# A change to a kernel

A Trainium2 kernel in raw Bass. Each change is traced through the code before it is run; then its result is given, and at the end why.

## The inputs

From the reference program:

~~~python
D_MODEL = 1024
BATCH = 1
SEQ = 1024
DEPTH = 2
DEC_BATCH = 8
DEC_SEQ = 16
PAST_LEN = 512
CHUNK = 64
N_MIXERS = 2
N_A = (DEPTH + 1) // 2
N_B = DEPTH // 2
A_HEADS = 16
A_KV_HEADS = 4
A_HEAD_DIM = D_MODEL // A_HEADS
A_GROUP = A_HEADS // A_KV_HEADS
IDX_HEADS = 8
IDX_DIM = 64
TOPK_MAX = 256
Q_BLOCK = 128
A_SPLITS = [A_HEADS * A_HEAD_DIM, A_KV_HEADS * A_HEAD_DIM, A_KV_HEADS * A_HEAD_DIM,
            IDX_HEADS * IDX_DIM, IDX_DIM, IDX_HEADS]
A_IN = sum(A_SPLITS)
GLA_HEADS = 4
GLA_DK = D_MODEL // 2 // GLA_HEADS
GLA_DV = D_MODEL // GLA_HEADS
GLA_RANK = 16
GLA_TAU = 16.0
GLA_CHUNK = 64
B_SPLITS = [GLA_HEADS * GLA_DK, GLA_HEADS * GLA_DK, GLA_HEADS * GLA_DV, D_MODEL, GLA_RANK]
B_IN = sum(B_SPLITS)
D_FF = 4 * D_MODEL
EPS = 1e-6
kernel_name = 'dsa_gla_streaming_encoder_step'
_drawn_inputs = setup_inputs
def setup_inputs(seed: int = 0) -> dict:
    key = jax.random.key(seed)
    ks = jax.random.split(key, 20)
    f32 = jnp.float32
    nrm = lambda k, shp, s: jax.random.normal(k, shp, f32) * s
    return {
        'x_prompt': nrm(ks[0], (BATCH, SEQ, D_MODEL), 1.0),
        'x_sample': nrm(ks[1], (DEC_BATCH, DEC_SEQ, D_MODEL), 1.0),
        'cache_k': nrm(ks[2], (N_A, DEC_BATCH, PAST_LEN, A_KV_HEADS, A_HEAD_DIM), 1.0),
        'cache_v': nrm(ks[3], (N_A, DEC_BATCH, PAST_LEN, A_KV_HEADS, A_HEAD_DIM), 1.0),
        'cache_kidx': nrm(ks[4], (N_A, DEC_BATCH, PAST_LEN, IDX_DIM), 1.0),
        'state_gla': nrm(ks[5], (N_B, DEC_BATCH, GLA_HEADS, GLA_DK, GLA_DV), 1.0),
        'norm_mix': 1.0 + nrm(ks[6], (DEPTH, D_MODEL), 0.01),
        'norm_ffn': 1.0 + nrm(ks[7], (DEPTH, D_MODEL), 0.01),
        'norm_final': 1.0 + nrm(ks[8], (D_MODEL,), 0.01),
        'a_w_in': nrm(ks[9], (N_A, D_MODEL, A_IN), D_MODEL ** -0.5),
        'a_w_o': nrm(ks[10], (N_A, A_HEADS * A_HEAD_DIM, D_MODEL), (A_HEADS * A_HEAD_DIM) ** -0.5),
        'b_w_in': nrm(ks[11], (N_B, D_MODEL, B_IN), D_MODEL ** -0.5),
        'b_w_a2': nrm(ks[12], (N_B, GLA_RANK, GLA_HEADS * GLA_DK), GLA_RANK ** -0.5),
        'b_b_a': nrm(ks[13], (N_B, GLA_HEADS * GLA_DK), 0.1),
        'b_norm': 1.0 + nrm(ks[14], (N_B, GLA_DV), 0.01),
        'b_w_o': nrm(ks[15], (N_B, GLA_HEADS * GLA_DV, D_MODEL), (GLA_HEADS * GLA_DV) ** -0.5),
        'ffn_w_up': nrm(ks[16], (DEPTH, D_MODEL, D_FF), D_MODEL ** -0.5),
        'ffn_w_down': nrm(ks[17], (DEPTH, D_FF, D_MODEL), D_FF ** -0.5),
    }
def setup_inputs(seed=0):
    import zlib
    import numpy as np
    out = dict(_drawn_inputs(seed))
    spreads = {}
    factors = {}
    for name, (base, spread) in spreads.items():
        noise = np.random.default_rng([zlib.crc32(name.encode()), seed]).standard_normal(out[name].shape)
        drawn = base * np.exp(spread * noise) if base else spread * noise
        out[name] = __import__('jax').numpy.asarray(drawn.astype(out[name].dtype))
    for name, factor in factors.items():
        out[name] = (out[name] * factor).astype(out[name].dtype)
    return out
~~~

## The kernel

This version passes the check below. Parts that the changes do not touch are left out, as marked.

~~~python
from contextlib import ExitStack
import numpy as np
import concourse.bass as bass
from concourse import mybir
F32 = mybir.dt.float32
F32R = mybir.dt.float32r
U32 = mybir.dt.uint32
BF16 = mybir.dt.bfloat16
F16 = mybir.dt.float16
ACT = mybir.ActivationFunctionType
ALU = mybir.AluOpType
AX = mybir.AxisListType
P = 128
D = 1024
KB = D // P
SEQ, DEC_B, DEC_T, PAST = 1024, 8, 16, 512
NT_P = SEQ // P
NT = NT_P + 1
TOK = NT * P
# ... lines 20 to 22 left out
HEADS, KVH, HD = 16, 4, 64
# ... lines 24 to 27 left out
GH, DK, DV, RANK = 4, 128, 256, 16
# ... lines 29 to 40 left out
class Block:
# ... lines 42 to 58 left out
    def sem(self, name):
        self.sems.append(self.nc.alloc_semaphore(f"{self.name}_{name}"))
        return self.sems[-1]
# ... lines 62 to 89 left out
class TokenStage:
# ... lines 91 to 101 left out
            self.psT = banks if banks is not None else b.ps(tag + "psT", [P, 2, 512])
# ... lines 103 to 148 left out
    def act_hi(self, e, t):
        for half in range(2):
            e.wait_ge(self.t_done, 2 * t + half + 1)
            e.activation(self.sh.xhi[:, 4 * half:4 * half + 4, self.cols(t)],
                         self.psT[:, (2 * t + half) % self.ring, :].rearrange("p (k c) -> p k c", k=4), ACT.Copy).then_inc(self.hi_done, 1)
# ... lines 154 to 179 left out
        for half in range(2):
# ... lines 181 to 191 left out
        for half in range(2):
# ... lines 193 to 205 left out
    def wait_ready(self, e, tiles):
        e.wait_ge(self.lo_done, 2 * tiles)
# ... lines 208 to 216 left out
class Gemm:
# ... lines 218 to 293 left out
    def act_first_hi(self, act, parts=(0, 1)):
        for r in parts:
            if not self.loaded:
                act.wait_ge(self.w0_in[r], 16)
            act.activation(self.sh.whi[self.first_part(r)], self.sh.raw[self.first_part(r)], ACT.Copy).then_inc(self.w0hi_done, 1)
# ... lines 299 to 315 left out
    def act_w_hi(self, act, ci):
# ... lines 317 to 322 left out
        act.activation(self.sh.whi[:, self.slot(ci), :, 0:M], self.sh.raw[:, self.slot(ci), :, 0:M], ACT.Copy).then_inc(self.whi_done, 1)
# ... lines 324 to 330 left out
    def sp_load_res(self, sp, u):
        if self.residual is not None:
            if u["i"] >= self.NB:
                sp.wait_ge(self.unit_out, u["i"] - self.NB + 1)
            c0 = u["c"] * self.cw
# ... lines 336 to 413 left out
    def act_evacuate(self, act, u):
# ... lines 415 to 417 left out
        act.activation(self.stage[0:m, s, 0:n], self.acc[0:m, u["i"] % self.NA, 0:n], ACT.Copy, scale=scale).then_inc(self.unit_out, 1)
# ... lines 419 to 424 left out
    def dve_evacuate(self, dve, u):
        self.wait_unit(dve, u)
        i, m, n, s = u["i"], u["m"], u["n"], u["i"] % self.NB
        rows = slice(0, m)
# ... lines 429 to 436 left out
        elif u["op"] == "silu":
            dve.wait_ge(self.sig_done, u["sig_before"] + 1)
            dve.tensor_tensor(self.stage[rows, s, 0:n], src, self.sig[rows, s, 0:n], ALU.mult).then_inc(self.unit_out, 1)
        elif u["op"] == "copy":
            dve.tensor_copy(self.stage[rows, s, 0:n], src).then_inc(self.unit_out, 1)
        else:
            dve.tensor_scalar(self.stage[rows, s, 0:n], src, u["op"], None, ALU.mult).then_inc(self.unit_out, 1)
class Wide(Gemm):
    KH = KB // 2
    def __init__(self, b, sh, groups, preset, slot0=0, h=None, residual=None, next_w=None, loaded=False, orders=None,
                 banks=None, begun=0, last_slot=None, there=0, split=0):
# ... lines 448 to 450 left out
    def steps(self, g, runs=(3, 3, 3)):
# ... lines 452 to 477 left out
    def act_w_hi(self, act, hi):
# ... lines 479 to 487 left out
        act.activation(self.whole(self.sh.whi, hi), self.whole(self.sh.raw, hi), ACT.Copy).then_inc(self.whi_done, 1)
# ... lines 489 to 527 left out
class Ranks:
    STEP = 32
# ... lines 530 to 547 left out
    def dve_evacuate(self, dve):
        dve.wait_ge(self.summed, 1)
        for g in range(NG):
            rows = slice(self.STEP * g, self.STEP * g + RANK)
            dve.tensor_copy(self.stage[rows, :], self.acc[rows, 0:GW]).then_inc(self.evacuated, 1)
# ... lines 553 to 558 left out
def out_phase(nc, name, sh, groups, residual, h, next_w, next_gamma, src_dram=None, loaded=False, order=None, there=(), banks=None,
              begun=0, last_stored=None):
    with Block(nc, name) as b:
        G = len(groups)
        gm = Wide(b, sh, groups, not loaded, h=h, residual=residual, next_w=next_w, loaded=loaded, orders={0: order} if order else None,
                  banks=banks, begun=begun, there=int(src_dram is None))
        st = None
        if src_dram is not None:
            st = TokenStage(b, sh, src_dram=src_dram, banks=b.ps("psT", [P, 4, 512]), order=order, there=there, last_stored=last_stored)
            b.sems.append(last_stored[0])
# ... lines 569 to 571 left out
        steps = [gm.steps(0, (3, 3, 3) if st else (4, 2, 3))] + [gm.steps(g) for g in range(1, G)]
# ... lines 573 to 668 left out
def gemm_phase(nc, name, sh, chunks, preset=False, slot0=0, src_dram=None, gamma=None, residual=None, h=None, next_w=None,
               next_gamma=None, spill=(), loaded=False, order=None, there=(), banks=None, pre=0, follow=None, last_stored=None, ident_table=None, keep=(), next_halves=(), ranks=None):
    with Block(nc, name) as b:
# ... lines 672 to 674 left out
        if src_dram is not None:
            st = TokenStage(b, sh, src_dram=src_dram, gamma=gamma, banks=b.ps("psT", [P, 4, 512]), order=order, there=there, last_stored=last_stored)
            if last_stored is not None:
                b.sems.append(last_stored[0])
# ... lines 679 to 854 left out
def mlp_phase(nc, name, sh, h, w_up, w_down, next_gamma, x_sums, next_w=None, y=None, banks=None, pre=0, s_hi=None):
# ... lines 856 to 864 left out
    S_END = DU * (NCH - 1)
# ... lines 866 to 888 left out
    with Block(nc, name) as b:
# ... lines 890 to 914 left out
        psT = b.ps("psT", [P, 2, 512])
# ... lines 916 to 932 left out
        tail = TokenStage(b, sh, src_sb=h, gamma=next_gamma, y=y, u=both_u, junk=B12u, g=B11u,
                          banks=psT, ready=lambda e, t: e.wait_ge(added, S_END + N1 + 2 * (t + 1)))
# ... lines 935 to 966 left out
        with b.program() as block:
# ... lines 968 to 1038 left out
            def _(act):
                def up_weights(f):
                    act.wait_ge(up_in, 16)
                    act.wait_ge(up_done, AFTER[f - 2] - pre)
                    act.activation(up_half(up_hi, f % 2), up_half(up_raw, f % 2), ACT.Copy).then_inc(up_hi_done, 1)
# ... lines 1044 to 1051 left out
                def s1_hi(q):
                    m = X_PIECES.index(("S1", q))
                    act.wait_ge(x_step, X_RAW[m])
                    act.activation(xs[:, 0, q, :], x_raw[m % XR], ACT.Copy).then_inc(s1_hi_done, 1)
                def x_hi(i, what, half, land):
# ... lines 1057 to 1060 left out
                    act.activation(x_to(0, half), x_half(land), ACT.Copy).then_inc(x_hi_done, 1)
                def sample(i, f, n):
                    act.wait_ge(squared, n)
                    act.activation(s_hi[:, f, :], hid[:, f, SEQ:TOK], ACT.Copy).then_inc(s_hi_done, 1)
                def weights(dst, src):
                    act.activation(dst, src, ACT.Copy).then_inc(w_hi_done, 1)
                def hidden(slot, src, at=h_mid):
                    act.activation(at[0][slot], src, ACT.Copy).then_inc(h_hi_done, 1)
# ... lines 1069 to 1088 left out
                def up_products(i, last):
# ... lines 1090 to 1094 left out
                    for u in range(4):
                        act.wait_ge(up_done, units(i) + (u + 1))
                        act.activation(cols_of(C12, u), bank_a[u], ACT.Copy).then_inc(copied, 1)
# ... lines 1098 to 1189 left out
                if next_w is not None:
                    act.wait_ge(up_in, 32)
                    act.wait_ge(dn_done, S_END + NT)
                    act.activation(up_hi[:, first_k, :], up_raw[:, first_k, :], ACT.Copy).then_inc(up_hi_done, 1)
# ... lines 1194 to 1197 left out
                if next_w is not None:
                    act.activation(up_hi[:, second_k, :], up_raw[:, second_k, :], ACT.Copy).then_inc(up_hi_done, 1)
# ... lines 1200 to 1777 left out
def project_and_score_phase(nc, name, sh, chunks, slot0, qiT, wt, score, cache_ki, ki_new, same_frame, s_bias, found,
                            k_new, cache_k, qT, pre_k, pre_nk, pre_q, q_blocks, pre_k1, banks, oT, last_stored, last_at):
    L_S, PB, CR = PAST + DEC_T, PAST // P, 3
    GH4, PAIRS = HEADS // KVH, KVH // 2
# ... lines 1782 to 1784 left out
    with Block(nc, name) as b:
        gm = Gemm(b, sh, chunks, True, slot0, acc_ring=2, orders={len(chunks) - 1: (2, 0, 1)}, banks=banks, pre=2,
# ... lines 1787 to 1811 left out
        w_done, turned, ki_hi_done, ki_lo_done = b.sem("w_done"), b.sem("turned"), b.sem("ki_hi_done"), b.sem("ki_lo_done")
        dots_done, relu_done, scored, filled = b.sem("dots_done"), b.sem("relu_done"), b.sem("scored"), b.sem("filled")
        FIRST = 4
# ... lines 1815 to 1821 stand in the diff
        s_rounds = list(range(S_ROUNDS))
        pe_time = dve_time = 0.0
        PE_COST = {"s_new": 0.2, "s_turn": 0.5, "s_dots": 1.0}
        items = [(t, ih) for t in CHOICE for ih in range(IH)]
        before_bits = IH * (1 + max(NUMBER[t] for t in SEARCHED))
        def index():
# ... lines 1828 to 1831 left out
            plan.append(("index", t, ih))
            return took + 0.11 * (t + 1), 0.16 * (t + 1) + 0.1
        def add_sums():
            took = 0.0
            while to_add:
                plan.append(("s_add", to_add.pop(0)[0], 0))
                took += 1.0
                if plan[-1][1] == DEC_B - 1:
                    plan.append(("s_score", 0, 0))
            return took
        def unit():
            u = units.pop(0)
            plan.append(("unit", u, 0))
            took = (2.9 if u["form"] == "N" else 4.2) + add_sums()
            if steps:
                plan.extend(steps[0])
                to_add.extend([x[1], 0] for x in steps[0] if x[0] == "s_dots")
                took += sum(PE_COST.get(x[0], 0.0) for x in steps.pop(0))
            return took
        def a_round():
            if not steps and not to_add and s_rounds:
                plan.append(("s_round", s_rounds.pop(0), 0))
# ... lines 1854 to 1903 left out
        with b.program() as block:
            @block.sync
            def _(sp):
# ... lines 1907 to 1918 left out
                def load_ki(x):
                    if x >= CR:
                        sp.wait_ge(dots_done, slot_no["s_turn", x - CR, 0] + 1)
# ... lines 1922 to 1939 left out
                def load_early_keys():
                    sp.wait_ge(dots_done, slot_no["s_turn", 5, 0] + 1)
                    wait_stored(gm.of[0][NT_P])
                    sp.dma_start(pre_nk[:, 2 * PB * ID:3 * PB * ID], k_new).then_inc(early_in, 16)
                    sp.wait_ge(turned, 2)
# ... lines 1945 to 1995 left out
            def _(pe):
                for r in range(2):
# ... lines 1998 to 2000 left out
                    mm.then_inc(turned, 1)
# ... lines 2002 to 2009 left out
                for kind, t, ih in plan:
# ... lines 2011 to 2034 left out
                    elif kind == "s_dots":
                        if t == 0:
                            pe.wait_ge(qi_in, 16 * IH)
                        pe.wait_ge(relu_done, slot_no["s_turn", t, 0] + 1)
# ... lines 2039 to 2053 left out
            def _(act):
                def q_hi(x):
# ... lines 2056 to 2058 left out
                    act.activation(q_split[:, x % 2, :, :], q_in[:, x % 2, :, :], ACT.Copy).then_inc(q_hi_done, 1)
                for u in gm.units[:gm.pre]:
                    gm.act_evacuate(act, u)
                for r in range(2):
                    act.wait_ge(turned, r + 1)
                    act.activation(ki_hi[:, r * 512:(r + 1) * 512], slot[:, r, 0, :], ACT.Copy).then_inc(ki_hi_done, 1)
# ... lines 2065 to 2077 left out
                for kind, t, ih in plan:
# ... lines 2079 to 2098 left out
                    elif kind == "s_new":
                        act.activation(nkiT[:, :], src[0:ID, 0, 0:P], ACT.Copy).then_inc(relu_done, 1)
                    elif kind == "s_turn":
                        if t >= 2:
                            act.wait_ge(dots_done, slot_no["s_dots", t - 2, 0] + 1)
                        act.activation(ckiT[:, t % 2, :], src[0:ID, 0, :], ACT.Copy).then_inc(relu_done, 1)
# ... lines 2105 to 2173 left out
ATT_ORDER = [NT_P, 7, 6, 5, 4, 1, 3, 0, 2]
def attention_phase(nc, name, ident, qT, k_out, v_out, score, cache_k, cache_v, k_new, v_new, s_bias, o, found, begun,
                    pre_k, pre_nk, pre_q, q_blocks, pre_k1, spare_w, spare_x, next_w, oT_tile, q_stored, ot_last, last_stored):
    SAMPLE, ORDER = NT_P, ATT_ORDER
    PROMPT = [t for t in ORDER if t != SAMPLE]
    GH4 = HEADS // KVH
    PAIRS, PB, L_S = KVH // 2, PAST // P, PAST + DEC_T
    assert DEC_B * PAIRS == HEADS
    SR = 3
    N = NT * HEADS
    tile_at = lambda n: ORDER[n // HEADS]
    start_of = {t: HEADS * i for i, t in enumerate(ORDER)}
    prompt_no = {t: i for i, t in enumerate(PROMPT)}
    length = lambda n: L_S if tile_at(n) == SAMPLE else (tile_at(n) + 1) * P
    stream = lambda n: ((n - start_of[SAMPLE]) // PAIRS, n % PAIRS)
# ... lines 2189 to 2196 stand in the diff
        pair, y = quad((n - HEADS) // GH4)
# ... lines 2198 to 2213 stand in the diff
    def outs(g):
        first = start_of[SAMPLE] // GH4
        return g + max(0, min(g - first, HEADS // GH4))
    STORES = lambda t: PAIRS * 2 * GH4 if t == SAMPLE else 1
    def stored_before(i):
        return 16 * sum(STORES(ORDER[j]) for j in range(i % 2, i, 2))
    left = [t for t in CHOICE if t not in SEARCHED for _ in range(rounds_of(t) - begun.get(t, 0))]
    late = [t for t in CHOICE if t in left]
    PARTS = {}
    for i, t in enumerate(SEARCHED):
        for part in range(Found.PARTS):
            PARTS[(1, 2, 4, 7, 10)[part] if i == 0 else HEADS + 2 * part] = (i, part)
    rounds_at = []
    for n in range(N):
        now = [left.pop(0)] if left and n >= 3 and n not in PARTS else []
        assert not left or n < start_of[left[0]] - 1
        rounds_at.append(now)
    assert not left
    with Block(nc, name) as b:
        ch, fo = Choice(b, score, begun), Found(b, score, found)
        kin = b.sb("k_in", [P, NT_P, KVH, HD])
# ... lines 2235 to 2237 left out
        q_in = TwoSlots(*(tile[:, :].rearrange("p (h n) -> p h n", h=HEADS) for tile in (spare_w, spare_x)))
        q_split = b.sb("q_split", [P, 2, HEADS, P], F32R)
        q_s, q_new = q_blocks[:, :].rearrange("p (a b n) -> p a b n", a=PAIRS, b=DEC_B), pre_q[:, 0:PAIRS * GH4 * P].rearrange("p (a g n) -> p a g n", a=PAIRS, g=GH4)
        PR = 2 * SR + 2
        probs_T = b.sb("probs_T", [P, PR, SEQ])
        ck_of = lambda s: ck[:, (s - 2) % SR, :, :] if s >= 2 else (ck0, ck1)[s]
        ck, cv = (probs_T[:, i * SR:(i + 1) * SR, :].rearrange("p s (k c) -> p s k c", k=PB) for i in range(2))
        oT = oT_tile[:, :].rearrange("p (q c) -> p q c", q=2)
        b.sems.append(q_stored[0])
# ... lines 2247 to 2254 left out
        nm = b.sb("neg_max", [P, 4])
        den, rden = b.sb("den", [P, 4, GH4]), b.sb("rden", [P, 2, GH4])
        ot = TwoSlots(ot_last[:, :], b.sb("o_tile", [P, D]))
        slot = b.ps("slot", [P, 2, 2, 512])
        psT = b.ps("psT", [P, 2, 512])
        pv = b.ps("pv", [P, 2, 512])
        k_loaded, v_loaded = b.sem("k_loaded"), b.sem("v_loaded")
        q_loaded = [b.sem("q_loaded0"), b.sem("q_loaded1")]
        next_in = b.sem("next_in")
        ck_in, cv_in = ([b.sem(f"{what}_in{i}") for i in range(SR)] for what in ("ck", "cv"))
        q_hi_done, q_lo_done = b.sem("q_hi_done"), b.sem("q_lo_done")
        qs_done, k_doubled, k_lo_done, new_v_in = b.sem("qs_done"), b.sem("k_doubled"), b.sem("k_lo_done"), b.sem("new_v_in")
        opened = b.sem("opened")
        qk_done, masked, exp_done = b.sem("qk_done"), b.sem("masked"), b.sem("exp_done")
        turned, turned_out, pv_done = b.sem("turned"), b.sem("turned_out"), b.sem("pv_done")
# ... lines 2270 to 2275 stand in the diff
                def load_q(x):
                    t = PROMPT[x]
                    if x == 0:
# ... lines 2279 to 2295 left out
                last_of = lambda s: start_of[SAMPLE] + (s + 1) * PAIRS - 1
                def load_keys(s):
                    if s >= SR + 2:
                        sp.wait_ge(turned, key_bank[last_of(s - SR)] + 1)
                    sp.dma_start(ck_of(s), cache_k[s].rearrange("(k p) c -> p k c", p=P)).then_inc(ck_in[s % SR], 16)
                def load_values(s):
# ... lines 2302 to 2314 stand in the diff
                load_values(3)
                load_keys(5)
                load_q(1)
                load_values(4)
                load_keys(6)
                load_values(5)
                load_keys(7)
                load_values(6)
                sp.dma_start(vin[:, :, :], v_out.rearrange("(t p) c -> p t c", p=P)).then_inc(v_loaded, 16)
                load_values(7)
                for i, t in enumerate(ORDER):
                    if t != SAMPLE and prompt_no[t] + 2 < NT_P:
# ... lines 2327 to 2330 left out
                    if t != SAMPLE:
                        sp.dma_start(o[t * P:(t + 1) * P, :], ot[:, i % 2, :]).then_inc(o_stored[i % 2], 16)
                        continue
                    rows = o[SEQ:TOK, :].rearrange("(s t) (a c) -> a t s c", t=DEC_T, a=PAIRS)
                    for r in range(2):
                        for g in range(GH4):
                            p0, c0 = r * HD + g * DEC_T, (r * GH4 + g) * HD
                            tile = ot[p0:p0 + DEC_T, i % 2, :].rearrange("p (s a d) -> p s a d", a=PAIRS, d=HD)
                            for a in range(PAIRS):
                                sp.dma_start(rows[a][:, :, c0:c0 + HD], tile[:, :, a, :]).then_inc(o_stored[i % 2], 16)
# ... lines 2341 to 2343 left out
            def _(pool):
                pool.memset(open_[:, :, :], 0.0).then_inc(opened, 1)
                pool.memset(none[:, :], 0.0).then_inc(opened, 1)
                pool.wait_ge(opened, 2)
# ... lines 2348 to 2355 stand in the diff
                        .then_inc(k_doubled, 1)
                pool.wait_ge(k_doubled, NT_P)
                for x in range(NT_P):
# ... lines 2359 to 2362 left out
            def _(pe):
                def bank_free(i):
                    if i >= 2:
                        pe.wait_ge(turned_out, i - 1)
                        if i - 2 in prep_at:
                            pe.wait_ge(k_lo_done, prep_at[i - 2] + 1)
                for pair in range(PAIRS):
                    mm = pe.transpose(psT[:, 0, pair * P:(pair + 1) * P], nk[:, pair * P:(pair + 1) * P], ident[:, :])
                mm.then_inc(turned, 1)
                def turn_prompt_keys(r):
# ... lines 2373 to 2375 left out
                    for v in range(KVH):
                        mm = pe.transpose(psT[:, i % 2, v * P:(v + 1) * P], twice[:, r % 2, v, :, :].rearrange("p r d -> p (r d)"), ident[:, :])
                    mm.then_inc(turned, 1)
                def turn_keys(n):
# ... lines 2380 to 2383 left out
                    for k in range(PB):
                        mm = pe.transpose(psT[:, i % 2, k * P:(k + 1) * P], ck_of(s)[:, k, pair * P:(pair + 1) * P],
                                          ident[:, :])
                    mm.then_inc(turned, 1)
                def logits(n):
                    t, L, hd = tile_at(n), length(n), n % HEADS
                    if n >= 2:
                        pe.wait_ge(masked, n - 1)
                    if t == SAMPLE:
                        s, pair = stream(n)
                        pe.wait_ge(turned_out, key_bank[n] + 1)
# ... lines 2395 to 2416 left out
                def turn(n):
                    pe.wait_ge(exp_done, n + 1)
                    for x, i in enumerate(bank_of[n]):
                        bank_free(i)
                        for j, c0 in enumerate(range(4 * x * P, min(4 * (x + 1) * P, length(n)), P)):
                            w = min(P, length(n) - c0)
                            mm = pe.transpose(psT[0:w, i % 2, j * P:(j + 1) * P], lg[:, n % LR, c0:c0 + w], ident[:, :])
                        mm.then_inc(turned, 1)
                def stream_values(n):
                    dst = pv[:, n // GH4 % 2, n % GH4 * P:(n % GH4 + 1) * P]
                    pe.wait_ge(turned_out, bank_of[n][-1] + 1)
                    if n >= 2 * GH4 and n % GH4 == 0:
                        pe.wait_ge(o_done, outs(n // GH4 - 1))
                    s, pair = stream(n)
                    pe.wait_ge(cv_in[s % SR], 16 * (s // SR + 1))
                    if n == 0:
                        pe.wait_ge(new_v_in, 16)
                    for k in range(PB):
                        pe.matmul(dst, probs_T[:, probs_slot(n), k * P:(k + 1) * P],
                                  cv[:, s % SR, k, pair * P:(pair + 1) * P], start=(k == 0), stop=False)
                    pe.matmul(dst, probs_T[0:DEC_T, probs_slot(n), PAST:PAST + P], nv[:, s, pair * P:(pair + 1) * P],
                              start=False, stop=True).then_inc(pv_done, 1)
                def values(q, half):
                    n0, (pair, _) = quad_at(q), quad(q)
                    J = tile_at(n0) + 1
                    if half == 0:
                        pe.wait_ge(turned_out, bank_of[n0 + GH4 - 1][-1] + 1)
                        pe.wait_ge(o_done, outs(HEADS // GH4 + q - 1))
                        if q == 0:
                            pe.wait_ge(v_loaded, 16)
                    for j in range(J * half // 2, J * (half + 1) // 2):
                        for r in range(2):
                            v, s0 = 2 * pair + r, probs_slot(n0 + 2 * r)
                            mm = pe.matmul(pv[r * HD:(r + 1) * HD, q % 2, 0:2 * P], vin[:, j, v * HD:(v + 1) * HD],
                                           probs_T[:, s0:s0 + 2, j * P:(j + 1) * P], start=(j == 0), stop=(j == J - 1))
                    if half == 1:
                        mm.then_inc(values_done, 1)
# ... lines 2454 to 2458 left out
                for n in range(-1, N + 8):
                    if n + 1 in key_bank:
                        turn_keys(n + 1)
                    if n in PREP:
# ... lines 2463 to 2472 stand in the diff
                        turn_back(BACK_AT[n])
            @block.scalar
            def _(act):
                def q_hi(x):
                    act.wait_ge(q_loaded[x % 2], 32 * (x // 2 + 1))
                    if x >= 2:
                        act.wait_ge(qk_done, start_of[PROMPT[x - 2]] + HEADS)
                    act.activation(q_split[:, x % 2, :, :], q_in[:, x % 2, :, :], ACT.Copy).then_inc(q_hi_done, 1)
                act.wait_ge(turned, 1)
                act.activation(nkT[:, :, :], psT[:, 0, 0:PAIRS * P].rearrange("p (a n) -> p a n", n=P), ACT.Copy)\
                    .then_inc(turned_out, 1)
                for pair in range(PAIRS):
                    act.activation(q_s[0:HD, pair, :, 0:HD].rearrange("p b (g t) -> p g b t", t=DEC_T),
                                   q_new[0:HD, pair, :, :].rearrange("p g (b t) -> p g b t", t=DEC_T), ACT.Copy)\
                        .then_inc(qs_done, 1)
                def prompt_keys_hi(r):
                    i = prep_bank[r]
                    act.wait_ge(turned, i + 1)
                    act.activation(k_hi[:, :, r * P:(r + 1) * P], psT[:, i % 2, :].rearrange("p (v n) -> p v n", v=KVH),
                                   ACT.Copy).then_inc(turned_out, 1)
                def keys_out(n):
                    i = key_bank[n]
                    act.wait_ge(turned, i + 1)
                    if n >= 2:
                        act.wait_ge(qk_done, n - 1)
# ... lines 2498 to 2503 stand in the diff
                                act.wait_ge(pv_done, n - 1)
                        elif n < HEADS + 2 * GH4:
# ... lines 2506 to 2522 stand in the diff
                        prompt_keys_hi(PREP[n])
                    if n == 9:
# ... lines 2525 to 2532 stand in the diff
                        t, L = tile_at(n), length(n)
                        act.wait_ge(masked, n + 1)
                        if n >= 4 * GH4:
                            act.wait_ge(rden_done, n // GH4 - 3)
                        x = lg[:, n % LR, 0:L]
                        act.activation(x, x, ACT.Exp, bias=nm[:, n % 4:n % 4 + 1], scale=-1.0,
                                       accum_out=den[:, n // GH4 % 4, n % GH4:n % GH4 + 1]).then_inc(exp_done, 1)
                        if n % HEADS == HEADS - 1 and t != SAMPLE and prompt_no[t] + 2 < NT_P:
                            q_hi(prompt_no[t] + 2)
            @block.vector
            def _(dve):
                def prompt_keys_lo(r):
                    i, cols = prep_bank[r], slice(r * P, (r + 1) * P)
# ... lines 2546 to 2551 stand in the diff
                    dve.reciprocal(rden[:, g % 2, :], den[:, g % 4, :]).then_inc(rden_done, 1)
                    dve.wait_ge(rden_done, g + 1)
                    if x == 0 and stored_before(i):
                        dve.wait_ge(o_stored[i % 2], stored_before(i))
                    if ORDER[i] == SAMPLE:
                        dve.wait_ge(pv_done, GH4 * (g + 1))
                        dst = ot[:, i % 2, x * GH4 * HD:(x + 1) * GH4 * HD].rearrange("p (h d) -> p h d", d=HD)
                        by = rden[:, g % 2, :].unsqueeze(2).broadcast_to([P, GH4, HD])
                        for r in range(2):
                            half = slice(r * HD, (r + 1) * HD)
                            src = pv[half, g % 2, :].rearrange("p (h c) -> p h c", h=GH4)
                            dve.tensor_tensor(dst[half], src[:, :, half], by[half], ALU.mult).then_inc(o_done, 1)
                    else:
                        q = g - HEADS // GH4
                        dve.wait_ge(turned_back, q + 1)
                        pair, y = quad(q)
                        dst = ot[:, i % 2, :].rearrange("p (a r y x d) -> p a r y x d", a=PAIRS, r=2, y=2, x=2)[:, pair, :, y, :, :]
                        by = rden[:, g % 2, :].rearrange("p (r x) -> p r x", r=2).unsqueeze(3).broadcast_to([P, 2, 2, HD])
                        dve.tensor_tensor(dst, pv[:, q % 2, 2 * P:4 * P].rearrange("p (x r d) -> p r x d", x=2, r=2), by, ALU.mult)\
                            .then_inc(o_done, 1)
                dve.tensor_copy(rows_of[:, :, :].rearrange("p s (x f) -> p s x f", f=DEC_T),
                                ident[:, :].rearrange("p (s f) -> p s f", f=DEC_T).unsqueeze(2)
                                .broadcast_to([P, DEC_B, P // DEC_T, DEC_T])).then_inc(rows_done, 1)
# ... lines 2575 to 2581 stand in the diff
                            prompt_keys_lo(PREP[n])
                        dve.wait_ge(qk_done, n + 1)
                        if n == start_of[t] and (t < T0 or t == SAMPLE):
                            dve.wait_ge(opened, 2 + T0)
# ... lines 2586 to 2589 left out
                        if n >= LR:
                            dve.wait_ge(turned, bank_of[n - LR][-1] + 1)
                            dve.wait_ge(exp_done, n - LR + 1)
                        bias = open_[:, t, 0:L] if t < T0 else ch.scores(t) if t != SAMPLE else None
                        bias = none[:, :].unsqueeze(1).broadcast_to([P, 2, L // 2]) if t == SAMPLE else pieces(bias, L)
                        dve.tensor_tensor_reduce(pieces(lg[:, n % LR, 0:L], L), pieces(slot[:, n % 2, :, :], L),
                                                 bias, -1.0, -FILL, ALU.add, ALU.min,
                                                 nm[:, n % 4:n % 4 + 1]).then_inc(masked, 1)
                        if n in PARTS:
# ... lines 2599 to 2606 stand in the diff
    m = np.zeros((2, P, DEC_B, P), np.float32)
    for s in range(DEC_B):
        for x in range(P // DEC_T):
# ... lines 2610 to 2613 left out
def project_and_level_phase(nc, name, sh, chunks, slot0, qT, kT, aT, w_a2, b_a, masks, starts, ends, A_d, qe_d, kdT_d, v, early, banks, last_slot, early_S, state, left, left_stored):
# ... lines 2615 to 2617 left out
    with Block(nc, name) as b:
        gm = Wide(b, sh, chunks, True, slot0, banks=banks, last_slot=last_slot, begun=2, there=1, split=1)
# ... lines 2620 to 2629 left out
        G = b.ps("G", [P, 2, 512])
# ... lines 2631 to 2686 left out
        with b.program() as block:
            @block.sync
            def _(sp):
# ... lines 2690 to 2721 left out
                for kind, x, *more in plan:
# ... lines 2723 to 2729 left out
                    elif kind == "store":
                        i, rows = x % 2, slice(x * P, (x + 1) * P)
                        sp.wait_ge(g_out, last_g[x] + 1)
                        sp.dma_start(A_d[rows, :], A[:, i, :]).then_inc(A_stored[i], 16)
                        sp.wait_ge(qe_done, x + 1)
                        sp.dma_start(qe_d[rows, :], qe[:, i, :]).then_inc(qe_stored[i], 16)
                        sp.wait_ge(kdT_done, x + 1)
                        sp.dma_start(kdT_d[rows, :], kdT[:, i, :]).then_inc(kdT_stored[i], 16)
# ... lines 2738 to 2741 left out
                sp.wait_ge(early_in, 16 * (sum(len(tiles) for tiles in early) + len(early_S)))
# ... lines 2743 to 2814 left out
            def _(act):
                for kind, t, *more in plan:
# ... lines 2817 to 2853 left out
                    elif kind == "turned":
# ... lines 2855 to 2857 left out
                        act.activation(kdT[:, t % 2, :], tp[:, :], ACT.Copy).then_inc(kdT_done, 1)
# ... lines 2859 to 2911 left out
def state_phase(nc, name, sh, A_d, qe_d, kdT_d, v, g, ends, b_norm, state, stream_of, prompt_state, sample_state, next_w, early, next_acc, g_stored, early_S, left_stored):
# ... lines 2913 to 2925 left out
    with Block(nc, name) as b:
        rows, bn, mhalf = b.sb("rows", [P, DEC_B]), b.sb("bn", [P, DV]), b.sb("mhalf", [P, GH])
        A, qe, kdT, vt = (TwoSlots(*tiles, *(b.sb(f"{what}{r}", [P, n]) for r in range(len(tiles), R)))
                          for tiles, what, n in zip(early, ("A", "qe", "kdT", "v"), (HW, HW, HW, D)))
        b.sems.append(g_stored[0])
# ... lines 2931 to 2950 left out
        with b.program() as block:
            @block.sync
            def _(sp):
# ... lines 2954 to 2975 left out
                sp.dma_start(rows[:, :], stream_of).then_inc(const_in, 16)
# ... lines 2977 to 3101 left out
            def _(act):
# ... lines 3103 to 3108 left out
                for i in range(NT):
# ... lines 3110 to 3122 left out
                    if i == NT - 3:
                        act.wait_ge(next_in, 32)
                        act.activation(sh.hi0[:, :, :], sh.raw0[:, :, :], ACT.Copy).then_inc(next_hi, 1)
# ... lines 3126 to 3194 left out
def encoder(nc, x_prompt, x_sample, cache_k, cache_v, cache_kidx, state_gla, norm_mix, norm_ffn, norm_final,
# ... lines 3196 to 3208 left out
        return nc.dram_tensor(name, (rows, cols), F32, kind="Internal").ap()
# ... lines 3210 to 3216 left out
    def to_T(dst, r0, cols=CW):
        return lambda u: [(dst[r0 + u["j"]:r0 + u["j"] + u["m"], u["g"] * GW:(u["g"] + 1) * GW],
                           lambda s, m=u["m"]: s[0:m, :])]
    def to_N(tile, c0=0, n=CW, s0=0):
# ... lines 3221 to 3226 left out
    with ExitStack() as ctx:
# ... lines 3228 to 3239 left out
        with ExitStack() as scope:
# ... lines 3241 to 3249 left out
            with ExitStack() as inner:
                sh = Shared(nc, inner, "proj0", ident)
                acc2 = inner.enter_context(nc.psum_tensor("acc2", [P, 2, 512], F32))
                acc2 = [acc2[:, i, :] for i in range(2)]
                assert sum(NT if c["form"] == "N" else NG * c["w"].shape[1] // P for c in first) % 4 == 1
                gemm_phase(nc, "proj0a", sh, first, src_dram=either(xp, xs), gamma=norm_mix[0], next_w=rest[0]["w"], ident_table=ident_table,
                           banks=[None, *acc2, None], follow="N",
# ... lines 3257 to 3272 left out
        rest = [chunk(w1, 2 * HK + c, WW, "N", "copy", to_N(tile_of(gv), c, WW)) for c in range(0, D, WW)]
        rest += [chunk(w1, 2 * HK + D + c, WW, "N", "copy", to_N(tile_of(gg), c, WW)) for c in range(0, D, WW)]
# ... lines 3275 to 3338 left out
~~~

## The check

Each version is built for the chip and then run in the instruction-level simulator with its race detector on. The run must end, and the outputs must be finite and agree with the reference within bounds. A version can fail by a data race, a semaphore race, a deadlock, NaN or inf, wrong values, a read of memory that it has not written, or a refusal by the build. The simulator fills memory that was never written with NaN and refuses most reads of bytes that still belong to an earlier tile.

## Change 1, to the kernel above

~~~diff
--- before.py
+++ after.py
@@ -1815,7 +1815,7 @@
         plan, units = [], list(gm.units[FIRST:])
         rounds = [t for t in CHOICE if t not in SEARCHED for _ in range(rounds_of(t))]
         bits = list(range(BITS + 1))
-        steps = [[("s_new", 0, 0), ("s_turn", 0, 0)]]
+        steps = [[("s_new", 0, 0), ("s_turn", 0, 0)], []]
         for x in range(DEC_B):
             steps.append([("s_turn", x + 1, 0)][:x + 1 < DEC_B] + [("s_dots", x, 0)])
         to_add = []
@@ -2189,8 +2189,15 @@
     assert start_of[SAMPLE] == 0
     NQ = (N - HEADS) // GH4
     quad_at = lambda q: HEADS + GH4 * q
-    VALUES_AT = {quad_at(q) + 6 + 2 * half: (q, half) for q in range(NQ) for half in range(2)}
-    OUT_AT, BACK_AT, FINISH_AT = ({quad_at(q) + later: q for q in range(NQ)} for later in (9, 10, 11))
+    DEEP = (SAMPLE, 3, 0, 2)
+    lag = lambda n: 3 if tile_at(n) in DEEP else 2
+    TURN_AT = {}
+    for n in range(N):
+        TURN_AT.setdefault(n + lag(n), []).append(n)
+    VALUES_AT = {quad_at(q) + lag(quad_at(q)) + 4 + 2 * half: (q, half) for q in range(NQ) for half in range(2)}
+    OUT_AT, BACK_AT, FINISH_AT = ({quad_at(q) + lag(quad_at(q)) + later: q for q in range(NQ)} for later in (7, 8, 9))
+    on_dve = lambda n: tile_at(n) == 3 and n % 2 == 1
+    DVE_FROM = start_of[3]
     def quad(q):
         return q % (HEADS // GH4) // 2, q % 2
     def head(n):
@@ -2198,16 +2205,16 @@
         return (2 * pair + n % GH4 // 2) * GH4 + 2 * y + n % 2
     PREP = {n: r for r, n in enumerate((3, 5, 6, 8, 9, 11, 12, 14))}
     key_bank, prep_bank, bank_of, banks = {}, {}, {}, 1
-    for n in range(-1, N + 2):
+    for n in range(-1, N + 3):
         if n + 1 < N and tile_at(n + 1) == SAMPLE:
             key_bank[n + 1] = banks
             banks += 1
         if n in PREP:
             prep_bank[PREP[n]] = banks
             banks += 1
-        if n >= 2:
-            nb = -(-length(n - 2) // (4 * P))
-            bank_of[n - 2] = list(range(banks, banks + nb))
+        for m in TURN_AT.get(n, ()):
+            nb = -(-length(m) // (4 * P))
+            bank_of[m] = list(range(banks, banks + nb))
             banks += nb
     prep_at = {i: r for r, i in prep_bank.items()}
     probs_slot = lambda n: 2 * SR + n % 2 if n < HEADS else n % (2 * SR + 2)
@@ -2270,6 +2277,11 @@
         values_done, oT_out, turned_back = b.sem("values_done"), b.sem("oT_out"), b.sem("turned_back")
         rden_done, o_done = b.sem("rden_done"), b.sem("o_done")
         o_stored = [last_stored, b.sem("o_stored1")]
+        def turned_parts(n, x, i):
+            c0, c1 = 4 * x * P, min(4 * (x + 1) * P, length(n))
+            rows = P if (c1 - c0) % P == 0 else c1 - c0
+            cols = max(c1 - c0, P)
+            return probs_T[0:rows, probs_slot(n), c0:c0 + cols], psT[0:rows, i % 2, 0:cols]
         with b.program() as block:
             @block.sync
             def _(sp):
@@ -2302,13 +2314,16 @@
                     if s >= SR:
                         sp.wait_ge(pv_done, last_of(s - SR) + 1)
                     sp.dma_start(cv[:, s % SR, :, :], cache_v[s].rearrange("(k p) c -> p k c", p=P)).then_inc(cv_in[s % SR], 16)
+                def load_prompt_keys(tiles):
+                    sp.dma_start(kin[:, tiles, :, :].rearrange("p t v d -> p t (v d)"),
+                                 k_out.rearrange("(t p) c -> p t c", p=P)[:, tiles, :]).then_inc(k_loaded, 16)
+                load_keys(2)
                 load_values(0)
                 sp.dma_start(nv[:, :, :], v_new.rearrange("(b t) c -> t b c", t=DEC_T)).then_inc(new_v_in, 16)
-                sp.dma_start(kin[:, :, :, :].rearrange("p t v d -> p t (v d)"), k_out.rearrange("(t p) c -> p t c", p=P))\
-                    .then_inc(k_loaded, 16)
-                load_keys(2)
+                load_prompt_keys(slice(0, NT_P // 2))
                 load_values(1)
                 load_keys(3)
+                load_prompt_keys(slice(NT_P // 2, NT_P))
                 load_values(2)
                 load_keys(4)
                 load_q(0)
@@ -2348,8 +2363,8 @@
                 for t in range(T0):
                     pool.memset(open_[0:CHUNK, t, (t + 1) * P - CHUNK:(t + 1) * P], NEG).then_inc(opened, 1)
                 pool.wait_ge(opened, 2 + T0)
-                pool.wait_ge(k_loaded, 16)
                 for r in range(NT_P):
+                    pool.wait_ge(k_loaded, 16 if r < NT_P // 2 else 32)
                     if r >= 2:
                         pool.wait_ge(turned, prep_bank[r - 2] + 1)
                     pool.tensor_copy(twice[:, r % 2, :, :, :], kin[:, r, :, :].unsqueeze(2).broadcast_to([P, KVH, 2, HD]))\
@@ -2463,10 +2478,10 @@
                         turn_prompt_keys(PREP[n])
                     if 0 <= n < N:
                         logits(n)
-                    if 2 <= n < N + 2:
-                        turn(n - 2)
-                    if 3 <= n < HEADS + 3:
-                        stream_values(n - 3)
+                    if 4 <= n < HEADS + 4:
+                        stream_values(n - 4)
+                    for m in TURN_AT.get(n, ()):
+                        turn(m)
                     if n in VALUES_AT:
                         values(*VALUES_AT[n])
                     if n in BACK_AT:
@@ -2498,6 +2513,8 @@
                     act.activation(ckT[:, n % 2, :], psT[:, i % 2, :], ACT.Copy).then_inc(turned_out, 1)
                 def turn_out(n):
                     for x, i in enumerate(bank_of[n]):
+                        if n > DVE_FROM:
+                            act.wait_ge(turned_out, i)
                         act.wait_ge(turned, i + 1)
                         if n < HEADS:
                             if n >= 2:
@@ -2506,17 +2523,14 @@
                             act.wait_ge(pv_done, HEADS)
                         else:
                             act.wait_ge(values_done, (n - HEADS) // GH4 - 1)
-                        c0, c1 = 4 * x * P, min(4 * (x + 1) * P, length(n))
-                        rows = P if (c1 - c0) % P == 0 else c1 - c0
-                        cols = max(c1 - c0, P)
-                        act.activation(probs_T[0:rows, probs_slot(n), c0:c0 + cols], psT[0:rows, i % 2, 0:cols], ACT.Copy)\
-                            .then_inc(turned_out, 1)
+                        out, turned_bank = turned_parts(n, x, i)
+                        act.activation(out, turned_bank, ACT.Copy).then_inc(turned_out, 1)
                 def oT_copy(q):
                     act.wait_ge(values_done, q + 1)
                     if q >= 2:
                         act.wait_ge(turned_back, q - 1)
                     act.activation(oT[:, q % 2, :], pv[:, q % 2, 0:2 * P], ACT.Copy).then_inc(oT_out, 1)
-                for n in range(-1, N + 6):
+                for n in range(-1, N + 7):
                     if n + 1 in key_bank:
                         keys_out(n + 1)
                     if n in PREP:
@@ -2525,8 +2539,9 @@
                         q_hi(0)
                     if n == 11:
                         q_hi(1)
-                    if 2 <= n < N + 2:
-                        turn_out(n - 2)
+                    for m in TURN_AT.get(n, ()):
+                        if not on_dve(m):
+                            turn_out(m)
                     if n in OUT_AT:
                         oT_copy(OUT_AT[n])
                     if 0 <= n < N:
@@ -2546,6 +2561,13 @@
                     dve.wait_ge(turned_out, i + 1)
                     dve.tensor_tensor(k_lo[:, :, cols], psT[:, i % 2, :].rearrange("p (v n) -> p v n", v=KVH),
                                       k_hi[:, :, cols].bitcast(F32), ALU.subtract).then_inc(k_lo_done, 1)
+                def turn_out(n):
+                    for x, i in enumerate(bank_of[n]):
+                        dve.wait_ge(turned_out, i)
+                        dve.wait_ge(turned, i + 1)
+                        dve.wait_ge(values_done, (n - HEADS) // GH4 - 1)
+                        out, turned_bank = turned_parts(n, x, i)
+                        dve.tensor_copy(out, turned_bank).then_inc(turned_out, 1)
                 def finish(g):
                     i, x = g // KVH, g % KVH
                     dve.wait_ge(exp_done, GH4 * (g + 1))
@@ -2575,7 +2597,7 @@
                 for pair in range(PAIRS):
                     dve.tensor_copy(q_s[HD:P, pair, :, HD:P].rearrange("p b (g t) -> p g b t", t=DEC_T),
                                     q_new[HD:P, pair, :, :].rearrange("p g (b t) -> p g b t", t=DEC_T)).then_inc(qs_done, 1)
-                for n in range(N + 8):
+                for n in range(N + 9):
                     if n < N:
                         t, L = tile_at(n), length(n)
                         if n in PREP:
@@ -2599,8 +2621,11 @@
                             fo.dve_part(dve, *PARTS[n])
                         for tt in rounds_at[n]:
                             ch.dve_round(dve, tt)
-                    if GH4 <= n < HEADS + GH4 and n % GH4 == GH4 - 1:
-                        finish(n // GH4 - 1)
+                    for m in TURN_AT.get(n, ()):
+                        if on_dve(m):
+                            turn_out(m)
+                    if GH4 < n <= HEADS + GH4 and n % GH4 == 0:
+                        finish(n // GH4 - 2)
                     if n in FINISH_AT:
                         finish(HEADS // GH4 + FINISH_AT[n])
 def same_frame_table():
~~~

### Trace

1. The hunks, in order.
- `steps` gains an empty entry after the first: one more round of planning in the scoring phase.
- `lag`, `TURN_AT`, `VALUES_AT`, `OUT_AT`, `BACK_AT`, `FINISH_AT`, `on_dve`: the step numbers at which probabilities are turned, used and finished.
- Bank numbering runs to N+2 and follows `TURN_AT` (`psT`, `turned`, `turned_out`).
- `turned_parts`: slices of `probs_T` and `psT`.
- SP: `load_keys(2)` goes first. The `kin` load becomes two DMAs, both on `k_loaded`.
- Pool: waits for `k_loaded` at 16 or 32 by r.
- PE: `stream_values(n - 4)` now precedes the turns.
- ACT: `turn_out` waits on `turned_out` for n > 96. Its loop is longer.
- DVE: a `turn_out` for odd n of tile 3, later finishes, a longer loop.

2. Plan change. In `unit()` the empty entry makes `plan.extend([])` and adds nothing to `to_add`. `s_new` and `s_turn 0` stay first and `s_dots 0` moves one unit later. All engines walk the same `plan`, and the `slot_no` waits name entries, not positions. The left-out end of the planner may assert something, but no printed line conflicts.

3. Loop ends. `start_of` is 8:0, 7:16, 6:32, 5:48, 4:64, 1:80, 3:96, 0:112, 2:128, with N = 144. The last turn is 143+3 = 146, inside `range(-1, N + 3)`. The last quad starts at 140 with lag 3: values at 147 and 149, `OUT_AT` 150, `BACK_AT` 151, `FINISH_AT` 152. ACT ends at 150, PE at 151, DVE at 152. Every stage is reached. At lag 2→3, quad 92 uses 98 and 100, and quad 96 uses 103 and 105, so no dictionary key collides.

4. Bank order. In step n the numbering is keys, prep, then turns. PE does `turn_keys`, prep, `logits`, `stream_values`, `turn`; the middle two do not touch `turned`. At n = 18 the list is [15, 16] on every engine. Bank numbers agree with the `turned` count.

5. Does ACT's `act.wait_ge(pv_done, HEADS)` in `turn_out(16)`, step 18, lock against PE? `stream_values(15)` is at PE step 19. PE's `turn(16)` needs only the banks of 15, which ACT's `turn_out(15)` frees first. PE step 19 runs `logits(19)`, needing masked 18, hence mask(17), which does not need ACT's step 18. Then `stream_values(15)` waits for the banks of 15, already out, and gives `pv_done` 16. Only after it does `turn(17)` need bank 16's release. The new PE order closes this cycle.

6. Ring of `lg`. mask(n) waits for `turned` of n-LR and `exp_done` n-LR+1. With lag 3, turn(n-3) is at PE step n after `logits(n)`, so LR = 3 or more works. LR = 2 would lock: mask(n+2) would need PE step n+3, whose `logits` needs masked n+2. LR's line is left out, so nothing is concluded from it.

7. Sample stream. `turn_out(n)` writes slot 6 + n % 2 after `pv_done` n-1, so `stream_values(n-2)` (PE step n+2) has finished reading. Finishes fall at DVE steps 8, 12, 16, 20 for g = 0..3. finish(0) needs `pv_done` 4, from `stream_values(3)` at PE step 7. `stream_values(8)` at step 12 wants `outs(1)` = 2, given by finish(0). exp(16) wants `rden_done` 1, also from finish(0). These close.

8. The DVE turns. n = 97: DVE step 100, after mask(100), waits for `turned_out` i (bank of 96, ACT step 99), `turned` i+1 (PE step 100) and `values_done` 19 (quad 18, half 1, PE step 96). ACT's n = 98 at step 101 waits for `turned_out` i, which is DVE's increment. Each increment is made only once all earlier ones are in, so no count on `turned_out` is ambiguous. The last odd one, 111, is followed by ACT's 112, which also waits since 112 > 96. The slot is n % 8; its last reader is quad Q-2, and `values_done` Q-1 covers it. PE refills a `psT` bank only after its `turned_out`. A `tensor_copy` from PSUM to SBUF is legal on VectorE, and tile 3 is one full 512-column bank.

9. `turned_parts` for the sample's second bank gives c0 = 512, c1 = 528, rows 16, cols 128, as the removed lines did. It is defined after `psT` and `probs_T`.

10. SP order. `load_keys(2)` writes `probs_T` slot 0 and increments `ck_in[2]`; nothing else before it uses either. `load_values(0)` keeps `cv_in[0]`. Later waits still resolve: `load_values(3)` needs `pv_done` 2 (PE step 5), and `load_keys(5)` needs the key bank of n = 5 (PE step 4). ACT's `q_hi(1)` at step 11 is after both.

11. The `kin` load. SP issues `load_prompt_keys(slice(0, 4))` with `.then_inc(k_loaded, 16)`, then `load_values(1)` (1 < SR = 3, no wait), `load_keys(3)` (3 < 5, no wait), then `load_prompt_keys(slice(4, 8))` with `.then_inc(k_loaded, 16)`. No wait sits between the two, so both can be in flight. Pool does `pool.wait_ge(k_loaded, 16 if r < NT_P // 2 else 32)` and reads `kin[:, 0]` at r = 0. Is 16 reached only by the first DMA?

12. The Trainium skill, page "DMA: Bandwidth & Descriptors", says a DMA's 16 comes as single increments from engines that finish independently, that completion is not in order per issuing engine, and that two DMAs in flight on one semaphore let a wait for the earlier one pass on the later one's increments. For example, 12 from the first and 4 from the second make 16 while part of tiles 0..3 is missing. Could another wait order them? Pool's preceding wait is on `opened`, its own memsets, and SP waits for nothing of Pool's before the second load. The question stays open: the wait for 16 can be met by different increments. The wait for 32 is sound, being the total.

13. Contrast with other streams here: `ck_in`, `cv_in` and `q_loaded` have a semaphore per slot, and printed shared ones such as `early_in` and `qi_in` are awaited at a total. The removed code had one `kin` DMA and one wait for 16. The intermediate wait is new.

14. Weighing. The schedule shift, the bank chain and the DVE copies close on the lines traced, apart from the unseen LR. The fault that stands on every schedule is the wait for 16 on `k_loaded` with two unordered DMAs behind it. The same gap permits a stale read of `kin`, but the ambiguous count is the first thing a detector meets. The forecast is a semaphore race; the remaining doubt is whether the detector treats two DMAs from one queue as ordered.

Verdict before the run: it fails with a semaphore race (chance of passing: 17 in 100).

### Result

The version failed with a semaphore race.

~~~text
SemaphoreRace: Pool (I-3922) waits for semaphore $108 att_k_loaded >= 16, which can be met by SP (I-3819) (incremented it to 16) and also by SP (I-3822) (incremented it to 32): on hardware the wait may pass after either.
~~~

## Trying a fix

Steps 11 and 12 found this: Pool's I-3922 is the wait for 16 on att_k_loaded, I-3819 and I-3822 the two `load_prompt_keys` DMAs reaching 16 and 32. Each half of `kin` needs its own semaphore, awaited at 16.

~~~diff
--- before.py
+++ after.py
@@ -2266,5 +2266,5 @@
         psT = b.ps("psT", [P, 2, 512])
         pv = b.ps("pv", [P, 2, 512])
-        k_loaded, v_loaded = b.sem("k_loaded"), b.sem("v_loaded")
+        k_loaded, v_loaded = [b.sem("k_loaded0"), b.sem("k_loaded1")], b.sem("v_loaded")
         q_loaded = [b.sem("q_loaded0"), b.sem("q_loaded1")]
         next_in = b.sem("next_in")
@@ -2315,14 +2315,14 @@
                         sp.wait_ge(pv_done, last_of(s - SR) + 1)
                     sp.dma_start(cv[:, s % SR, :, :], cache_v[s].rearrange("(k p) c -> p k c", p=P)).then_inc(cv_in[s % SR], 16)
-                def load_prompt_keys(tiles):
+                def load_prompt_keys(tiles, loaded):
                     sp.dma_start(kin[:, tiles, :, :].rearrange("p t v d -> p t (v d)"),
-                                 k_out.rearrange("(t p) c -> p t c", p=P)[:, tiles, :]).then_inc(k_loaded, 16)
+                                 k_out.rearrange("(t p) c -> p t c", p=P)[:, tiles, :]).then_inc(loaded, 16)
                 load_keys(2)
                 load_values(0)
                 sp.dma_start(nv[:, :, :], v_new.rearrange("(b t) c -> t b c", t=DEC_T)).then_inc(new_v_in, 16)
-                load_prompt_keys(slice(0, NT_P // 2))
+                load_prompt_keys(slice(0, NT_P // 2), k_loaded[0])
                 load_values(1)
                 load_keys(3)
-                load_prompt_keys(slice(NT_P // 2, NT_P))
+                load_prompt_keys(slice(NT_P // 2, NT_P), k_loaded[1])
                 load_values(2)
                 load_keys(4)
@@ -2365,5 +2365,5 @@
                 pool.wait_ge(opened, 2 + T0)
                 for r in range(NT_P):
-                    pool.wait_ge(k_loaded, 16 if r < NT_P // 2 else 32)
+                    pool.wait_ge(k_loaded[r // (NT_P // 2)], 16)
                     if r >= 2:
                         pool.wait_ge(turned, prep_bank[r - 2] + 1)
~~~

Each semaphore now has one DMA behind it, so 16 means that the whole half has landed, and r = 0..3 and r = 4..7 wait for the half they read. The cost is one more semaphore, which the pool very likely has. A left-out use of `k_loaded` would break on the list. The larger doubt is a second fault hidden by the first, in the shared `turned_out` or in the left-out LR; the traced lines close. Chance of passing: 77 in 100.

The patched version passed the check.

The pass confirms the pair of semaphores and shows no second fault. The patch cures the fault: SP's load order and the overlap of the two loads stay, and no wait is added. The try's "needs its own semaphore" is too strict: a wait for 32 in every round would also end the race, but rounds 0 to 3 would then wait for both halves. It gives up nothing of the change, and no other printed place calls for the same mending. The forecast's doubts about left-out uses of `k_loaded` and about LR did not come true. The patched version was not run on a chip.

## Why change 1 failed

The rule that decides the case is in the message and in the Trainium skill's page "DMA: Bandwidth & Descriptors": a count proves that the DMAs it counts have landed only if no other DMA in flight can supply part of it. The kernel before the change had one `kin` DMA and one wait for 16, so its count had one meaning.

On a chip `pool.tensor_copy` could copy stale `kin` bytes into `twice`; that page reports such stale reads on trn2 (this kernel: not run on a chip).

The trace in hindsight. The forecast before the first run was right, and steps 11 and 12 decided it.

Step 6's reason is wrong in "LR = 2 would lock: mask(n+2) would need PE step n+3, whose `logits` needs masked n+2". Masked n+2 counts masks 0 to n+1, so those logits do not need mask(n+2), and the cycle does not close as written. Step 6 also rested on the left-out LR, and step 2 on the unseen end of the planner.

The patched version keeps the schedule, bank and DVE hunks, so the check accepts them together; no run tested one alone. The message settles step 14's doubt: the detector does not treat these two DMAs as ordered, though SP issues both. Step 14's possible stale read of `kin` is absent from the patched version.

To carry over. When one DMA load is split into several on the same semaphore, check every wait for less than the total: if nothing holds the later DMA back until that wait has passed or the earlier parts have landed, give each part its own semaphore or wait for the total.
